# A change to a kernel

A Trainium2 kernel in raw Bass. Each change is traced through the code before it is run; then its result is given, and at the end why.

## The inputs

From the reference program:

~~~python
D_MODEL = 2048
BATCH = 1
SEQ = 256
DEPTH = 1
MEM_LEN = 256
DA_HEADS = 4
DA_HEAD_DIM = 128
DA_V_DIM = 2 * DA_HEAD_DIM
RET_HEADS = 4
RET_QK_DIM = 128
RET_V_DIM = 256
MIX_WIDTH = DA_HEADS * DA_V_DIM + RET_HEADS * RET_V_DIM
COL_SIZES = (
    DA_HEADS * 2 * DA_HEAD_DIM,
    DA_HEADS * 2 * DA_HEAD_DIM,
    DA_HEADS * DA_V_DIM,
    RET_HEADS * RET_QK_DIM,
    RET_HEADS * RET_QK_DIM,
    RET_HEADS * RET_V_DIM,
    RET_HEADS * RET_V_DIM,
)
IN_COLS = sum(COL_SIZES)
XATTN_HEADS = 4
XATTN_HEAD_DIM = D_MODEL // XATTN_HEADS
D_FF = ((8 * D_MODEL + 3 * 256 - 1) // (3 * 256)) * 256
BLOCK = 128
CHUNK = 128
NORM_EPS = 1e-6
NEG_INF = -1e30
HEAD_DIM = 128
N_Q_HEADS = 8
N_KV_HEADS = 2
GQA_GROUP = N_Q_HEADS // N_KV_HEADS
ATTN_WIDTH = N_Q_HEADS * HEAD_DIM
KV_WIDTH = N_KV_HEADS * HEAD_DIM
WINDOW = 128
SPAN = BLOCK + 2 * WINDOW
N_BUCKETS = 32
MAX_DISTANCE = 128
POOL_SIZES = (2, 4, 8, 16)
N_POOL_GROUPS = len(POOL_SIZES)
POOL_WIDTH = D_MODEL // 2
def setup_inputs(seed=0):
    out = dict(first_inputs(seed))
    for name, value in second_inputs(seed + 1).items():
        if name != "x":
            out[name + "_2"] = value
    return out
def setup_inputs(seed=0):
    import zlib
    import numpy as np
    out = dict(_drawn_inputs(seed))
    spreads = {}
    factors = {'lambda_q1': 6.964,
     'da_subln_g': 5.821,
     'norm_x_g': 8.0,
     'norm_mem_g': 8.0,
     'norm_ffn_g': 4.614,
     'norm_f_g': 2.869,
     'rel_bias_table_2': 8.0,
     'b_ada_2': 2.758,
     'pre_norm_g_2': 8.0,
     'post_norm_g_2': 41.553,
     'attn_sink_2': 8.0,
     'pool_scale_2': 24.238,
     'w_branch_attn_2': 3.903,
     'b_merge_2': 64.0}
    for name, (base, spread) in spreads.items():
        noise = np.random.default_rng([zlib.crc32(name.encode()), seed]).standard_normal(out[name].shape)
        drawn = base * np.exp(spread * noise) if base else spread * noise
        out[name] = __import__('jax').numpy.asarray(drawn.astype(out[name].dtype))
    for name, factor in factors.items():
        out[name] = (out[name] * factor).astype(out[name].dtype)
    return out
~~~

## The kernel

This version passes the check below. Parts that the changes do not touch are left out, as marked.

~~~python
import math
from collections import deque, namedtuple
from contextlib import ExitStack
import numpy as np
import concourse.bass as bass
from concourse import mybir
F32 = mybir.dt.float32
F32R = mybir.dt.float32r
ALU = mybir.AluOpType
ACT = mybir.ActivationFunctionType
AX_X = mybir.AxisListType.X
D = 2048
S = 256
P = 128
PW = 512
EPS = 1e-6
NEG = -1e30
# ... lines 18 to 23 stand in the diff
def shape_constants():
    p = np.arange(P)
    ident = np.eye(P, dtype=np.float32)
# ... lines 27 to 39 left out
    mg = np.zeros((P, 4, 2, S), np.float32)
# ... lines 41 to 55 left out
    return {"c_ident": ident, "c_bias": bias.reshape(P, -1), "c_dec": dec.reshape(P, -1),
            "c_mg": mg.reshape(P, -1), "c_oh": oh}
def layouts(v):
    rows = [v["norm_mix_g"][0], v["norm_x_g"][0], v["norm_mem_g"][0], v["norm_ffn_g"][0], v["pre_norm_g_2"][0],
            v["da_subln_g"][0], v["pool_scale_2"][0], v["b_ada_2"][0][0:D], v["b_ada_2"][0][D:2 * D]]
    return {"columns": np.concatenate([np.asarray(r).reshape(-1, P) for r in rows]).T,
            "x_t": np.asarray(v["x"])[0].T, "mem_t": np.asarray(v["mem"])[0].T}
Panel = namedtuple("Panel", "kind i w col rows stagger")
Step = namedtuple("Step", "p half n tiles made end")
MEANS = ("x", "d0", "d1", "d2", "d3", "e0", "e1", "e2", "e3", "r2", "mem", "r3", "rr0", "rr1", "out0", "out1")
ROOTS = ("x", "d0", "d1", "d2", "d3", "e0", "e1", "e2", "e3", "r2", "mem", "r3", "rr0", "r10", "rr1", "r11",
         "out0", "out1")
SIGNALS = (
    "raw0", "raw1", "raw2", "raw3", "raw_first", "hi", "lo", "lo_pool", "half", "t0_end", "ada",
    "t0_full", "t1_full", "t0_free", "t1_free", "a0_full", "a1_full", "a0_free", "a1_free",
# ... lines 71 to 77 stand in the diff
    "sig", "d_nm", "d_exp", "d_aa", "c_nm", "c_p", "tbx", "w_nm", "w_exp", "w_r", "mg_sum", "mg_sig", "mg_a",
    "x_new", "gf_x", "hs0", "hs1", "mod_act", "mod_dve", "mod_hi", "mod0", "mod1", "shift", "scale", "x_out",
    "rows", "last_act", "last_pool", "prod", "dve", "act",
)
class Bank:
    def __init__(self, ap, full, free):
        self.ap, self.full, self.free, self.fills = ap, full, free, {}
    def fill(self, what):
        assert what not in self.fills
        self.fills[what] = len(self.fills)
        return self.fills[what]
    def n(self, what):
        return self.fills[what] + 1
# ... lines 91 to 93 left out
    def start(self, job):
        self.queue.append(job)
# ... lines 96 to 103 left out
def pause(n):
    for _ in range(n):
        yield
def panel_table(a):
    def rows(version, n, first=0):
        return tuple((j * PW, (version, first + j)) for j in range(n))
    w_in, w_o, w2 = a["w_in"][0], a["w_o"][0], a["w_in_2"][0]
    x, mem, mod = rows("x", 4), rows("mem", 4), rows("mod", 4)
    table = [Panel(kind, i, w_in, col, x, None) for kind, i, col in (
        ("tq", 0, 0), ("tq", 1, 1024), ("v", 0, 2048), ("tq", 2, 512), ("tq", 3, 1536), ("v", 1, 2560),
        ("tq", 4, 3072), ("tq", 5, 3584), ("v", 2, 4096), ("rg", 0, 5120), ("v", 3, 4608), ("rg", 1, 5632))]
# ... lines 115 to 150 stand in the diff
        self.base, n = [], 0
        for p in panels:
            self.base.append(n)
            n += 2 * len(p.rows)
# ... lines 155 to 157 left out
        kv = self.index["kv", 0]
        self.pool_halves = range(self.base[kv], self.end[kv])
        self.items, self.item_of, self.ada_before = [], [], {}
        self._items()
        last, before, lies = {}, {}, {}
        for i, p in enumerate(panels):
            for j, (_, key) in enumerate(p.rows):
                last[key] = self.base[i] + 2 * j + 2
# ... lines 166 to 169 left out
        self.free = {key: last[before[key]] if key in before else 0 for key in last}
    def _steps(self):
        steps, done = [], 0
        for i, p in enumerate(self.panels):
# ... lines 174 to 177 left out
            for h, tiles in order:
                made = min(done + HALVES, self.total)
                done += 1 in tiles
                steps.append(Step(i, h, self.base[i] + h, tiles, made, h == n - 1))
        return steps
    def _items(self):
        early = [(g, k) for g in range(2) for k in range(16)]
        late = [(2, k) for k in range(16)]
        count, ada = 0, []
        for i, p in enumerate(self.panels):
            for kc in range(len(p.rows)):
                self.ada_before[len(self.item_of)] = ada
# ... lines 190 to 196 stand in the diff
        assert not early and not late and not ada
    def lo_count(self, n):
# ... lines 199 to 201 left out
def build_program(nc, a, out):
    with ExitStack() as ctx:
        def sb(name, shape, dt=F32):
            return ctx.enter_context(nc.sbuf_tensor(name, shape, dt))
        s = {name: ctx.enter_context(nc.semaphore(f"s_{name}")) for name in SIGNALS}
        raw = sb("raw", [P, RAWS, 2048])
# ... lines 208 to 224 stand in the diff
            if len(dims) == 2:
                ap = ap.rearrange("p (a b) -> p a b", a=dims[0])
            return ap
        ps = [ctx.enter_context(nc.psum_tensor(f"ps{i}", [P, 512], F32)) for i in range(8)]
        T = [Bank(ps[4 + b], s[f"t{b}_full"], s[f"t{b}_free"]) for b in range(2)]
        A = [Bank(ps[6 + b], s[f"a{b}_full"], s[f"a{b}_free"]) for b in range(2)]
        panels = panel_table(a)
        stream = Stream(panels)
        index = stream.index
        def bank_of(p, t):
            return ps[2 * (p % 2) + t]
        def ev(p, t):
            return s[f"ev{p % 2}{t}"], p // 2 + 1
# ... lines 238 to 244 stand in the diff
        root_col = {name: z(2) for name in ROOTS}
        ss_x, ss_2, ss_3, ss_m, ssf, ssg, sso = (z(8) for _ in range(7))
        ss_d, ss_e = [z(2) for _ in range(4)], [z(2) for _ in range(4)]
        sums = {name: z(2) for name in ("x", "r2", "r3", "mem", "out0", "out1")}
# ... lines 249 to 253 left out
        d_nm, d_rs, d_rr, d_cf = ([z(4) for _ in range(4)] for _ in range(4))
        c_nm, c_nms, c_rs, c_rr = ([z(2) for _ in range(4)] for _ in range(4))
        w_nm, w_nm2, w_rs, w_es, w_tot, w_rr = ([z(2) for _ in range(8)] for _ in range(6))
        def gcols(key, j):
            return [G[:, VEC_ROWS[key] + 4 * j + k:VEC_ROWS[key] + 4 * j + k + 1] for k in range(4)]
        CB, TQ, QT, KT = region(0, 6), region(6, 4, 2, PW), region(10, 4, 4, S), region(14, 4, 4, S)
        V = [region(18, 4, 2, PW), region(32, 4, 2, PW)]
# ... lines 261 to 267 stand in the diff
        TQ2, XKT, XV = region(36, 4, 2, PW), region(0, 16, 16, S), region(16, 16, 2, D)
        PC, PTC, QTC = region(32, 2, 2, S), region(34, 2, 2, S), region(40, 4, 4, S)
        GF, ACC = region(0, 8), [region(8, 8), region(32, 8)]
        ZG, SG2, HH = region(16, 4, 2, PW), region(20, 4, 2, PW), region(24, 4, 2, PW)
        OH, VR, TBX = region(40, 2), region(42, 2), region(44, 0.5)
        TMP, HS = [region(16, 2), region(18, 2)], [region(k, 2) for k in (20, 22, 28, 30)]
        KV, TQ3, QT3 = region(0, 4, 2, PW), region(4, 4, 2, PW), region(8, 4, 4, S)
        KT3, PT3, BH = region(12, 2, 2, S), region(14, 2, 2, S), region(16, 8)
# ... lines 276 to 285 stand in the diff
        memT_v = a["mem_t"].rearrange("(k p) s -> p k s", p=P)
        ada_v = a["w_ada_2"][0].rearrange("(p k) n -> p k n", k=16)
        out_v = out[0].rearrange("(t p) n -> p t n", p=P)
        merge_cols = [b * D + n * PW for n in range(4) for b in range(2)]
        first_order, second_order = ((0, 0), (1, 0)), ((0, 1), (1, 1), (2, 0), (2, 1), (3, 0), (3, 1))
        mod_order = first_order + second_order
        def hs_of(j, t):
            return HS[mod_order.index((j, t)) % 4]
        def hs_done(j, t):
            return s[f"hs{j % 2}"], 2 * (j // 2) + t + 1
        def tmp_before(j, t):
            n = mod_order.index((j, t))
# ... lines 298 to 311 left out
        def tensor_program(e):
            jobs = Jobs()
            met = set()
            def take(bank, label):
                n = bank.fill(label)
                if n:
                    e.wait_ge(bank.free, n)
# ... lines 319 to 325 left out
            def wait_panel(p):
                for t in range(2):
                    e.wait_ge(*ev(p, t))
            def wait_ready(version, c, tiles):
# ... lines 330 to 333 left out
                elif version == "xo":
                    e.wait_ge(A[1].free, A[1].n(f"xo{c}"))
                elif version == "mod":
                    for t in tiles:
                        e.wait_ge(s[f"mod{t}"], c + 1)
                else:
                    e.wait_ge(T[1].free, T[1].n(f"{version}{c}"))
            def to_stationary(label, src):
                for b in range(2):
                    turn(b, label, src)
                    yield
# ... lines 345 to 418 left out
            def cross_head(h, p):
# ... lines 420 to 443 left out
                wait_panel(index["xv", h])
# ... lines 445 to 461 left out
            def column_sums(g):
                yield
                e.wait_ge(s["ada"], 16 * (g + 1))
                for b in range(4):
                    bank = T[b % 2]
                    take(bank, f"acc{g}_{b}")
                    for k in range(4):
                        ins = e.transpose(bank.ap[:, k * P:(k + 1) * P],
                                          ACC[g][:, (4 * b + k) * P:(4 * b + k + 1) * P], ident[:, :])
                    ins.then_inc(bank.full, 1)
                    if b == 1:
                        yield
                yield
# ... lines 475 to 533 left out
            def pool_job(i):
                wg = WG.rearrange("p (g n) -> p g n", g=4)
                mg = MG_.rearrange("p (g t n) -> p g t n", g=2, t=2)
                wait_panel(index["pu", i])
                e.wait_ge(s["mg"], 16 * (i + 1))
# ... lines 539 to 550 left out
                for t in range(2):
                    take(A[t], f"pp{i}")
                    for gl in range(2):
                        for c in range(2):
                            ins = e.matmul(A[t].ap[:, gl * S:(gl + 1) * S], PLT[:, 2 * gl + c, t * 128:(t + 1) * 128],
# ... lines 556 to 559 left out
                    e.wait_ge(A[t].free, A[t].n(f"pp{i}"))
                yield from to_stationary(f"yp{i}", Y)
# ... lines 562 to 571 stand in the diff
                    take(bank, f"gr{j}")
                    e.matmul(bank.ap[:, :], ones[:, :], ACG[:, j * PW:(j + 1) * PW], start=True,
                             stop=True).then_inc(bank.full, 1)
                    yield
            def begin(p, t):
# ... lines 577 to 583 left out
                elif kind == "rg":
                    jobs.start(ret_pair(i, index["v", 2 + i]))
# ... lines 586 to 597 left out
                elif kind == "e" and i == 3:
                    jobs.start(pause(2))
# ... lines 600 to 606 left out
                    jobs.start(turn_q3(i, p))
                elif kind == "ga":
# ... lines 609 to 614 stand in the diff
                if panels[p].kind == "o" and panels[p].i == 3:
                    jobs.start(mem_split(c))
                    if c == 3:
                        jobs.start(pause(4))
                        jobs.start(turn_x("hx3", 3, p))
            e.wait_ge(s["ones"], 1)
            for _ in range(WARM):
                e.matmul(A[1].ap[:, 0:P], ones[:, :], ones[:, :], start=True, stop=True)
            for job in (pause(1), pause(1), pause(5), pause(4)):
                jobs.start(job)
            made = 0
            for st in stream.steps:
# ... lines 627 to 634 stand in the diff
                key = panel.rows[c][1]
                if (key, st.tiles) not in met:
                    met.add((key, st.tiles))
                    wait_ready(*key, st.tiles)
                e.wait_ge(s["lo_pool" if st.n in stream.pool_halves else "lo"], stream.lo_count(st.n))
                if st.half == 0 and st.p >= 2:
                    for t in st.tiles:
                        e.wait_ge(*ev(st.p - 2, t))
# ... lines 643 to 664 left out
        def scalar_program(e):
# ... lines 666 to 668 left out
            def done(ins, name):
                count[name] += 1
                ins.then_inc(s[name], 1)
                return count[name]
# ... lines 673 to 677 left out
            def split(bank, b, label, key, cols=None):
                hi = two(hi_lo(key)[0], b)
                e.wait_ge(bank.full, bank.n(label))
                if b == 0 and stream.free[key]:
                    e.wait_ge(s["half"], stream.free[key])
                if cols is None:
                    ins = e.activation(hi, bank.ap[:, :], ACT.Copy)
                else:
                    for k in range(2):
                        sl = slice(k * 256, k * 256 + 256)
                        ins = e.activation(hi[:, sl], bank.ap[:, sl], ACT.Copy, scale=cols[2 * b + k])
                st_count[label, b] = done(ins, "st_hi")
            def to_stationary(label, key, cols=None):
                for b in range(2):
                    split(T[b], b, label, key, cols)
                    yield
# ... lines 694 to 696 left out
            def wait_sum(p, t):
                if panels[p].stagger == "last" and t == 0:
                    e.wait_ge(s["t0_end"], 1 if panels[p].kind == "e" else 2)
                else:
                    e.wait_ge(s["half"], stream.end[p])
            def wait_panel(p):
                for t in range(2):
                    e.wait_ge(*ev(p, t))
            def scaled(p, dst, root):
                wait_sum(p, 0)
                e.wait_ge(s["r"], root_n(root))
                e.activation(dst[:, 0, :], bank_of(p, 0)[:, :], ACT.Copy,
                             scale=root_col[root][:, 0:1]).then_inc(ev(p, 0)[0], 1)
            def plain(p, dst):
                wait_sum(p, 0)
                e.activation(dst[:, 0, :], bank_of(p, 0)[:, :], ACT.Copy).then_inc(ev(p, 0)[0], 1)
            sg_before = {}
            def sigmoids(p, sg, name, root):
                wait_sum(p, 0)
                if name in sg_before:
                    e.wait_ge(*ev(sg_before[name], 1))
# ... lines 718 to 723 left out
            def split_x(j):
                hi, _ = hi_lo(("x", j))
# ... lines 726 to 789 left out
            def split_mem(j):
                hi, _ = hi_lo(("mem", j))
                e.wait_ge(s[f"mt_t{j}"], 16)
                e.wait_ge(s["half"], stream.free["mem", j])
# ... lines 794 to 829 left out
            def down2(p, j):
                for t in range(2):
                    c = 4 * t + j
                    xs = X[:, t, j * PW:(j + 1) * PW]
                    e.wait_ge(*ev(p, t))
# ... lines 835 to 837 left out
            def scale_chunk(j, t):
                e.wait_ge(s["r"], root_n(f"rr{t}"))
                before = mod_order.index((j, t)) - 4
                if before >= 0:
                    jb, tb = mod_order[before]
                    e.wait_ge(T[1].full, T[1].n(f"mod{jb}{tb}"))
                done(e.activation(hs_of(j, t), X[:, t, j * PW:(j + 1) * PW], ACT.Copy,
                                  scale=root_col[f"rr{t}"][:, t:t + 1]), "hs1")
            def last_down(p, t):
                xs, x3 = X[:, t, 3 * PW:], HH[:, t, :]
                e.wait_ge(*ev(p, t))
# ... lines 849 to 860 left out
            def modulated(j, t, following):
# ... lines 862 to 869 left out
                if before:
                    e.wait_ge(s[f"mod{before[1]}"], before[0] + 1)
                for k in range(2):
                    c, sl = 4 * j + k, slice(k * P, (k + 1) * P)
# ... lines 874 to 878 left out
                e.wait_ge(s["half"], stream.free["mod", j])
# ... lines 880 to 902 left out
            def window_group(g):
                for hl in range(4):
                    yield from window_head(4 * g + hl)
                yield from to_stationary(f"ya{g}", ("ya", g))
            def pool_job(i):
# ... lines 908 to 912 left out
                yield
                yield from to_stationary(f"yp{i}", ("yp", i), gcols("pscale", i))
# ... lines 915 to 921 stand in the diff
            def out_square(p, j, t):
                wait_sum(p, t)
                square(bank_of(p, t)[:, :], sso[:, 4 * t + j:4 * t + j + 1], "sqo")
            def last_out(p, t):
                out_square(p, 3, t)
                e.wait_ge(s["r"], root_n(f"out{t}"))
                e.wait_ge(*ev(p, t))
                o = OO[3][:, t, :]
                done(e.activation(o, o, ACT.Copy, scale=root_col[f"out{t}"][:, 0:1]), "last_act")
            def begin(p, t):
# ... lines 932 to 983 left out
                elif kind == "gp":
                    sigmoids(p, SG3, "g3", None)
# ... lines 986 to 991 stand in the diff
                    for tt in range(2):
                        out_square(p, i, tt)
                elif kind == "out":
                    last_out(p, t)
            def after(p, c):
                if panels[p].kind == "o" and panels[p].i == 3:
                    jobs.start(split_mem(c))
                    if c == 3:
                        jobs.start(mem_stats())
                        jobs.start(turn_x("hx3", ("hx", 3), gcols("nx", 3)))
            made = 0
            def make(upto):
# ... lines 1004 to 1009 stand in the diff
                        e.wait_ge(s["raw_first"], 16)
                    else:
# ... lines 1012 to 1016 left out
            squares[:] = "act", done(e.activation(junk[:, 0:4], mhalf, ACT.Copy), "act")
            e.dma_start(G[:, 0:VEC_N], a["columns"]).then_inc(s["cols"], 16)
            e.dma_start(ident[:, :], a["c_ident"]).then_inc(s["ident"], 16)
            for _ in split_x(0):
                make(2)
            for _ in split_x(1):
# ... lines 1023 to 1035 left out
        def vector_program(e):
# ... lines 1037 to 1039 left out
            def done(ins, name="dve"):
                count[name] += 1
                ins.then_inc(s[name], 1)
                return count[name]
# ... lines 1044 to 1052 left out
            def split(bank, b, label, key, cols=None):
# ... lines 1054 to 1057 left out
                else:
                    for k in range(2):
                        sl = slice(k * 256, k * 256 + 256)
                        ins = e.scalar_tensor_tensor(lo[:, sl], bank.ap[:, sl], cols[2 * b + k],
                                                     hi[:, sl].bitcast(F32), ALU.mult, ALU.subtract)
                ins.then_inc(bank.free, 1)
            def to_stationary(label, key, cols=None):
                for b in range(2):
                    split(T[b], b, label, key, cols)
                    yield
# ... lines 1068 to 1070 left out
            def wait_sum(p, t):
                if panels[p].stagger == "last" and t == 0:
                    e.wait_ge(s["t0_end"], 1 if panels[p].kind == "e" else 2)
                else:
                    e.wait_ge(s["half"], stream.end[p])
            def took(ins, p, t):
                ins.then_inc(ev(p, t)[0], 1)
# ... lines 1078 to 1094 left out
            def residual(p, j):
                wait_sum(p, 1)
                for t in range(2):
                    xs = X[:, t, j * PW:(j + 1) * PW]
                    took(e.tensor_tensor(xs, bank_of(p, t)[:, :], xs, ALU.add), p, t)
# ... lines 1100 to 1103 left out
                    done(e.scalar_tensor_tensor(lo[:, k, :], XT[j][:, k, :], gcols("mix", j)[k],
                                                hi[:, k, :].bitcast(F32), ALU.mult, ALU.subtract), "x_lo")
# ... lines 1106 to 1133 left out
            def diff_head(h, hl):
# ... lines 1135 to 1137 left out
                for i in range(2):
                    e.wait_ge(A[i].full, A[i].n(f"ds{h}"))
                    e.scalar_tensor_tensor(PR[:, i, :], A[i].ap[:, 0:384], 128.0 ** -0.5, head_cb[:, h, :], ALU.mult,
                                           ALU.add).then_inc(A[i].free, 1)
# ... lines 1142 to 1150 left out
                for q, sl in ((0, slice(0, 128)), (1, slice(128, 384))):
                    first = done(e.tensor_scalar(AA[:, sl], PR[:, 0, sl], rr[:, q:q + 1], None, ALU.mult))
# ... lines 1153 to 1171 left out
            def ret_pair(pr):
# ... lines 1173 to 1179 left out
                e.wait_ge(*ev(index["rg", pr], 1))
# ... lines 1181 to 1204 left out
                mean("mem", sums["mem"], 2, D, by_tile(ss_m))
# ... lines 1206 to 1228 left out
            def rel_rows():
# ... lines 1230 to 1233 left out
                for _ in range(4):
                    yield
            def add_ada(item):
                _, g, k = stream.items[item]
                acc, src = (ACC + [ACG])[g], raw[:, item % RAWS, :]
                if g == 0 and k == 0:
                    e.wait_ge(s["csilu"], 1)
                e.wait_ge(s[f"raw{item % RAWS}"], 16 * (item // RAWS + 1))
                if k == 0:
                    done(e.tensor_scalar(acc, src, csilu[:, 0:1], None, ALU.mult), "ada")
# ... lines 1244 to 1251 stand in the diff
                for b in range(4):
                    bank, label = T[b % 2], f"acc{g}_{b}"
                    e.wait_ge(bank.full, bank.n(label))
                    e.tensor_reduce(dst[:, 4 * b:4 * b + 4], bank.ap.rearrange("p (k n) -> p k n", k=4), AX_X,
                                    ALU.add).then_inc(bank.free, 1)
                    if b == 1:
                        yield
                e.wait_ge(T[1].free, T[1].n(f"acc{g}_3"))
                r0 = VEC_ROWS["b" + key]
                ins = e.tensor_tensor(dst, dst, G[:, r0:r0 + 16], ALU.add)
                if key == "scale":
                    after_own(done(ins))
                    ins = e.scalar_tensor_tensor(dst, dst, 1.0, G[:, 64:80], ALU.add, ALU.mult)
# ... lines 1265 to 1277 stand in the diff
                    yield
            def up(p, i):
                wait_sum(p, 1)
                for t in range(2):
                    e.wait_ge(*ev(index["g", i], t))
                    took(e.scalar_tensor_tensor(HH[:, t, :], bank_of(p, t)[:, :], root_col["r3"][:, t:t + 1],
                                                ZG[:, t, :], ALU.mult, ALU.mult), p, t)
            def down2(p, j):
                residual(p, j)
# ... lines 1287 to 1290 left out
            def scale_chunk(j, t):
                e.wait_ge(s["r"], root_n(f"rr{t}"))
                before = mod_order.index((j, t)) - 4
                if before >= 0:
                    jb, tb = mod_order[before]
                    e.wait_ge(T[1].full, T[1].n(f"mod{jb}{tb}"))
                done(e.tensor_scalar(hs_of(j, t), X[:, t, j * PW:(j + 1) * PW], root_col[f"rr{t}"][:, t:t + 1], None,
                                     ALU.mult), "hs0")
            def last_down(p, t):
# ... lines 1300 to 1303 left out
                e.wait_ge(*ev(p, t))
# ... lines 1305 to 1324 left out
            def modulated(j, t, following):
# ... lines 1326 to 1331 left out
                if before:
                    e.wait_ge(s[f"mod{before[1]}"], before[0] + 1)
# ... lines 1334 to 1338 left out
                e.wait_ge(s["mod_hi"], mod_order.index((j, t)) + 1)
# ... lines 1340 to 1355 left out
            def window_head(g, hl):
                h = 4 * g + hl
                flat = SS[hl % 2].rearrange("p a b -> p (a b)")
                e.wait_ge(s[f"bh{g}"], 128)
                e.wait_ge(A[0].full, A[0].n(f"ws{h}"))
                e.scalar_tensor_tensor(flat, A[0].ap[:, :], 128.0 ** -0.5, BH[:, hl * 512:(hl + 1) * 512], ALU.mult,
                                       ALU.add).then_inc(A[0].free, 1)
# ... lines 1363 to 1378 left out
            def window_group(g):
                e.wait_ge(*ev(index["ga", g], 1))
                for hl in range(4):
                    yield from window_head(g, hl)
                yield from to_stationary(f"ya{g}", ("ya", g))
            def pool_job(i):
                yield
                yield
                for t in range(2):
                    e.wait_ge(*ev(index["gp", i], t))
# ... lines 1389 to 1391 left out
                yield from to_stationary(f"yp{i}", ("yp", i), gcols("pscale", i))
            def merge_gate(p, i):
# ... lines 1394 to 1414 stand in the diff
            def out_product(p, j, t):
                e.wait_ge(s["sqo"], 2 * j + t + 1)
                took(e.tensor_tensor(OO[j][:, t, :], bank_of(p, t)[:, :], ACG[:, j * PW:(j + 1) * PW], ALU.mult), p, t)
            def last_out(p, t):
                e.wait_ge(s["sqo"], 6 + t + 1)
                root = f"out{t}"
                mean(root, sums[root][:, 0:1], 1, D, sso[:, 4 * t:4 * t + 4])
                out_product(p, 3, t)
                e.wait_ge(s["r"], root_n(root))
                for j in range(3):
                    o, xs = OO[j][:, t, :], X[:, t, j * PW:(j + 1) * PW]
                    done(e.scalar_tensor_tensor(o, o, root_col[root][:, 0:1], xs, ALU.mult, ALU.add), "prod")
            def begin(p, t):
# ... lines 1428 to 1459 left out
                elif kind == "xo":
                    residual(p, i)
                    if i == 3:
                        e.wait_ge(s["sq3"], 8)
                        mean("r3", sums["r3"], 2, D, by_tile(ss_3))
                    jobs.start(to_stationary(f"hf{i}", ("hf", i), gcols("nffn", i)))
# ... lines 1466 to 1468 left out
                    gate(p, ZG, SG2, "r3")
                elif kind == "u":
# ... lines 1471 to 1477 stand in the diff
                    down2(p, i)
                elif kind == "e":
                    last_down(p, t)
                elif kind == "kv":
                    plain(p, KV)
                    jobs.start(pause(1))
# ... lines 1484 to 1493 left out
                    jobs.start(pool_job(i))
                elif kind == "m":
# ... lines 1496 to 1501 stand in the diff
                elif kind == "out" and i < 3:
                    e.wait_ge(s["rows"], 4)
# ... lines 1504 to 1507 left out
            def after(p, c):
                if panels[p].kind == "o" and panels[p].i == 3:
                    jobs.start(split_mem(c))
                    if c == 3:
                        jobs.start(mem_stats())
                        jobs.start(to_stationary("hx3", ("hx", 3), gcols("nx", 3)))
# ... lines 1514 to 1545 left out
        def pool_program(e):
# ... lines 1547 to 1559 left out
            def low_parts(upto):
                while made[0] < upto:
                    n = stream.pool_halves[made[0]]
                    made[0] += 1
                    src = raw[:, stream.item_of[n] % RAWS, n % 2 * 1024:(n % 2 + 1) * 1024]
# ... lines 1565 to 1567 left out
            def load_bias(g):
                for hl in range(4):
                    for t in range(2):
                        src = bass.AP(scratch.tensor, (4 * g + hl) * P * 512 + 256 - 128 * t, [[511, P], [1, S]])
                        e.dma_start(BH[:, (2 * hl + t) * S:(2 * hl + t + 1) * S], src).then_inc(s[f"bh{g}"], 16)
            def load_pool(i):
                e.dma_start(WG.rearrange("p (g n) -> p g n", g=4), a["w_pool_group_2"][0][2 * i:2 * i + 2]
                            .rearrange("g (k p) n -> p (g k) n", p=P)).then_inc(s["wg"], 16)
# ... lines 1576 to 1582 stand in the diff
            e.wait_ge(s["raw3"], 16)
            for j in range(4):
                e.dma_start(X[:, :, j * PW:(j + 1) * PW], x_v[:, :, j * PW:(j + 1) * PW]).then_inc(s[f"x{j}"], 16)
            e.dma_start(CB, a["c_bias"]).then_inc(s["attn_bias"], 16)
            for i, k in enumerate(("lambda_q1", "lambda_k1", "lambda_q2", "lambda_k2")):
                e.dma_start(lam_rows[:, i, :], a[k][0].partition_broadcast(P)).then_inc(s["lam"], 16)
            e.dma_start(ccol, a["c_2"][0].rearrange("(p k) -> p k", k=16)).then_inc(s["c"], 16)
            e.dma_start(sink, a["attn_sink_2"][0].partition_broadcast(P)).then_inc(s["sink"], 16)
# ... lines 1591 to 1599 left out
            e.wait_ge(s["half"], stream.base[index["o", 1]] + 4)
# ... lines 1601 to 1610 left out
            e.wait_ge(s["half"], stream.end[index["g", 0]])
            e.dma_start(GF, a["norm_f_g"].partition_broadcast(P)).then_inc(s["norm_f"], 16)
# ... lines 1613 to 1620 left out
            e.wait_ge(s["half"], stream.end[index["kv", 0]])
# ... lines 1622 to 1627 left out
            e.wait_ge(s["dots"], 2)
            e.wait_ge(s["half"], stream.end[index["gp", 0]])
# ... lines 1630 to 1645 stand in the diff
            for t in range(2):
                root_of(f"out{t}", 1)
                o, xs = OO[3][:, t, :], X[:, t, 3 * PW:]
                e.wait_ge(s["last_act"], t + 1)
                e.wait_ge(s["x_out"], 8)
                e.tensor_tensor(o, o, xs, ALU.add).then_inc(s["last_pool"], 1)
        def sync_program(e):
            def load(i):
                slot, kind = i % RAWS, stream.items[i][0]
                if i >= RAWS:
                    wait_taken(i - RAWS)
                if kind == "w":
                    _, p, kc = stream.items[i]
                    r0, col = panels[p].rows[kc][0], panels[p].col
                    src = panels[p].w[r0:r0 + PW, col:col + PW].rearrange("(k p) n -> p k n", p=P)
                    dst = raw[:, slot, :].rearrange("p (k n) -> p k n", k=4)
                else:
                    _, g, k = stream.items[i]
# ... lines 1664 to 1669 left out
            def wait_taken(i):
                if stream.items[i][0] == "ada":
                    _, g, k = stream.items[i]
                    e.wait_ge(s["ada"], 16 * g + k + 1)
                else:
                    n = half_of[i]
                    e.wait_ge(s["lo_pool" if n in stream.pool_halves else "lo"], stream.lo_count(n))
# ... lines 1677 to 1682 left out
            for t in range(2):
                for j in range(4):
# ... lines 1685 to 1688 left out
                    e.dma_start(out_v[:, t, j * PW:(j + 1) * PW], OO[j][:, t, :]).then_inc(s["out"], 16)
# ... lines 1690 to 1693 left out
        def _(e):
            tensor_program(e)
        @block.scalar
        def _(e):
            scalar_program(e)
        @block.vector
        def _(e):
            vector_program(e)
        @block.gpsimd
        def _(e):
            pool_program(e)
        @block.sync
        def _(e):
# ... lines 1707 to 1720 left out
~~~

## The check

Each version is built for the chip and then run in the instruction-level simulator with its race detector on. The run must end, and the outputs must be finite and agree with the reference within bounds. A version can fail by a data race, a semaphore race, a deadlock, NaN or inf, wrong values, a read of memory that it has not written, or a refusal by the build. The simulator fills memory that was never written with NaN and refuses most reads of bytes that still belong to an earlier tile.

## Change 1, to the kernel above

~~~diff
--- before.py
+++ after.py
@@ -18,6 +18,7 @@
 RAWS = 4
 HALVES = 4
 WARM = 18
+ZCOLS = 460
 VEC_ROWS = {"mix": 0, "nx": 16, "nmem": 32, "nffn": 48, "pre": 64, "subln": 80, "pscale": 82,
             "bshift": 90, "bscale": 106}
 VEC_N = 122
@@ -71,7 +72,7 @@
     "ev00", "ev01", "ev10", "ev11",
     "cols", "ident", "xt0", "xt1", "xt2", "xt3", "x0", "x1", "x2", "x3", "lam", "c", "sink", "tbl", "attn_bias",
     "decay", "mt_t0", "mt_t1", "mt_t2", "mt_t3", "mt0", "mt1", "norm_f", "onehot", "rel", "bh0", "bh1", "wg", "mg",
-    "b_merge", "b_gate", "gain0", "gain1", "out",
+    "b_merge", "b_gate0", "b_gate1", "gain0", "gain1", "out",
     "mhalf", "ones", "tbl_zero", "nlam", "dots", "edots", "sub", "nsink", "csig", "csilu", "ms", "r",
     "x_sq", "d_sq", "e_sq", "sq2", "m_sq", "sq3", "sqf", "sqg", "sqo",
     "x_hi", "x_lo", "mem_hi", "mem_lo", "st_hi",
@@ -115,36 +116,28 @@
     for kind, w, met in (("o", w_o, rows("mix", 4)), ("xk", a["w_xk"][0], mem), ("xv", a["w_xv"][0], mem),
                          ("xq", a["w_xq"][0], rows("hx", 4)), ("xo", a["w_xo"][0], rows("xo", 4))):
         table += [Panel(kind, j, w, j * PW, met, None) for j in range(4)]
-    for first, n, down in ((0, 6, "d"), (6, 5, "e")):
+    for first, n, down in ((0, 4, "d"), (4, 4, "d"), (8, 3, "e")):
         for i in range(first, first + n):
             table.append(Panel("g", i, a["w_gate"][0], i * PW, rows("hf", 4), None))
             table.append(Panel("u", i, a["w_up"][0], i * PW, rows("hf", 4), None))
         h = tuple((i * PW, ("h", i)) for i in range(first, first + n))
-        table += [Panel(down, j, a["w_down"][0], j * PW, h, "last" if (down, j) == ("e", 3) else None)
+        done = first if down == "d" else 0
+        table += [Panel(down, done + j, a["w_down"][0], j * PW, h, "last" if (down, j) == ("e", 3) else None)
                   for j in range(4)]
     table += [Panel("kv", 0, w2, 1024, mod, "first")]
     table += [Panel(kind, i, w2, col, mod, None) for kind, i, col in (
         ("q", 0, 0), ("ga", 0, 1536), ("q", 1, 512), ("ga", 1, 2048), ("pu", 0, 2560), ("gp", 0, 3584),
         ("pu", 1, 3072), ("gp", 1, 4096))]
-    for group in ((0,), (1,), (2, 3)):
-        for n in group:
-            table += [Panel("m", 2 * n + b, a["w_merge_2"][0], b * D + n * PW, mod, None) for b in range(2)]
-        for n in group:
-            table.append(Panel("ba", n, a["w_branch_attn_2"][0], n * PW, rows("ya", 2), None))
-            table.append(Panel("bp", n, a["w_branch_pool_2"][0], n * PW, rows("yp", 2), None))
+    table += [Panel("m", 2 * n + b, a["w_merge_2"][0], b * D + n * PW, mod, None) for n in range(4) for b in range(2)]
+    for n in range(4):
+        table.append(Panel("ba", n, a["w_branch_attn_2"][0], n * PW, rows("ya", 2), None))
+        table.append(Panel("bp", n, a["w_branch_pool_2"][0], n * PW, rows("yp", 2), None))
     table += [Panel("out", j, a["w_out_2"][0], j * PW, rows("mg", 4), "last" if j == 3 else None) for j in range(4)]
     return table
 def place_of(version, c):
-    if version in ("x", "hx", "hf", "mod"):
+    if version in ("x", "hx", "hf", "mod", "mg"):
         return "a", c
-    if version in ("mix", "mem", "xo", "ya"):
-        return "b", c
-    if version == "yp":
-        return "b", 2 + c
-    if version == "h":
-        i = c if c < 6 else c - 6
-        return ("b", i) if i < 4 else ("c", i - 4)
-    return ("c", c) if c < 2 else ("a", c - 2)
+    return "b", 2 + c if version == "yp" else c % 4
 class Stream:
     def __init__(self, panels):
         self.panels, self.index = panels, {(p.kind, p.i): i for i, p in enumerate(panels)}
@@ -190,7 +183,7 @@
                 self.item_of += [len(self.items)] * 2
                 self.items.append(("w", i, kc))
                 count, ada = count + 1, []
-                for todo, first in ((early, self.index["g", 0] + 1), (late, self.index["m", 2])):
+                for todo, first in ((early, self.index["g", 0] + 1), (late, self.index["m", 1])):
                     if todo and i >= first and count % 2 == 0:
                         ada.append(len(self.items))
                         self.items.append(("ada", *todo.pop(0)))
@@ -208,17 +201,15 @@
         whi = sb("whi", [P, HALVES, 1024], F32R)
         wlo = sb("wlo", [P, HALVES, 1024], F32R)
         at = {"a": (sb("ah", [P, 16, S], F32R), sb("al", [P, 16, S], F32R)),
-              "b": (sb("bh", [P, 16, S], F32R), sb("bl", [P, 16, S], F32R)),
-              "c": (sb("ch", [P, 8, S], F32R), sb("cl", [P, 8, S], F32R))}
+              "b": (sb("bh", [P, 16, S], F32R), sb("bl", [P, 16, S], F32R))}
         X = sb("X", [P, 2, D])
-        FR = sb("FR", [P, 45 * 256])
+        FR = sb("FR", [P, 178 * 64])
         ident = sb("ident", [P, P])
         ones = sb("ones", [P, P])
         G = sb("G", [P, P])
-        Z = sb("Z", [P, 640])
-        junk = sb("junk", [P, 512])
+        Z = sb("Z", [P, ZCOLS])
+        junk = sb("junk", [P, 512], mybir.dt.bfloat16)
         tbl = sb("tbl", [P, 8])
-        BB = sb("bb", [P, 512])
         scratch = nc.dram_tensor("rel_bias_rows", [8, P, 512], F32, kind="Internal").ap()
         def region(kb, size, *dims):
             ap = FR[:, int(kb * 256):int((kb + size) * 256)]
@@ -238,7 +229,7 @@
         zcol = [0]
         def z(n):
             zcol[0] += n
-            assert zcol[0] <= 640
+            assert zcol[0] <= ZCOLS
             return Z[:, zcol[0] - n:zcol[0]]
         mhalf = z(4)
         mean_col = {name: z(2) for name in MEANS}
@@ -261,7 +252,7 @@
         PR, AA, AAT = region(22, 3, 2, 384), region(25, 1.5), region(26.5, 1.5)
         MX, GR, SG = region(28, 4, 2, PW), region(36, 4, 2, PW), region(40, 4, 2, PW)
         head_cb = CB.rearrange("p (h n) -> p h n", h=4)
-        lam_rows = BB[:, :].rearrange("p (a b) -> p a b", a=4)
+        lam_rows = region(36, 2, 4, P)
         XT = [region(6 + 4 * j, 4, 4, S) for j in range(4)]
         MTT = [region(16 + 4 * j, 4, 4, S) for j in range(4)]
         MT = [region(32, 4, 2, PW), region(40, 4, 2, PW)]
@@ -276,10 +267,12 @@
         SS = [region(24, 2, 2, S), region(26, 2, 2, S)]
         SG3, GS, Y = region(28, 4, 2, PW), [region(32, 4, 2, PW), region(36, 4, 2, PW)], region(40, 4, 2, PW)
         PLT, WG, MG_ = region(8, 4, 4, S), region(16, 4), region(20, 4)
-        SIG = [region(k, 4, 2, PW) for k in (0, 12, 24, 28)]
-        MGT = [region(32, 4, 2, PW), region(36, 4, 2, PW)]
-        ACG, BG, PG = region(16, 8), region(4, 8), [region(40, 2), region(42, 2)]
-        OO = [region(k, 4, 2, PW) for k in (0, 12, 24, 28)]
+        SIG = [region(4 * k, 4, 2, PW) for k in range(8)]
+        MGT = SIG[::2]
+        BB = [region(24, 2)] * 6 + [region(40, 2)] * 2
+        ACG, PG = region(32, 8), [region(40, 2), region(42, 2)]
+        BG = [region(k, 2) for k in (4, 6, 12, 14)]
+        OO = [SIG[k] for k in (0, 2, 4, 7)]
         x_v = a["x"][0].rearrange("(t p) n -> p t n", p=P)
         mem_v = a["mem"][0].rearrange("(t p) n -> p t n", p=P)
         xT_v = a["x_t"].rearrange("(k p) s -> p k s", p=P)
@@ -562,10 +555,8 @@
             def turn_merged(n):
                 yield
                 e.wait_ge(s["mg_a"], 2 * (n + 1))
-                yield from to_stationary(f"mg{n}", MGT[n % 2])
+                yield from to_stationary(f"mg{n}", MGT[n])
             def gate_rows():
-                yield
-                yield
                 e.wait_ge(s["ada"], 48)
                 for j in range(4):
                     bank = A[j % 2]
@@ -609,6 +600,8 @@
                     jobs.start(window_group(i))
                 elif kind == "gp":
                     jobs.start(pool_job(i))
+                elif kind == "ba" and i == 2:
+                    jobs.start(gate_rows())
                 elif kind == "bp":
                     jobs.start(turn_merged(i))
             def after(p, c):
@@ -627,8 +620,8 @@
                 for n in range(made, st.made):
                     for item in stream.ada_before.get(n, ()):
                         _, g, k = stream.items[item]
-                        if k == 15:
-                            jobs.start(gate_rows() if g == 2 else column_sums(g))
+                        if g < 2 and k == 15:
+                            jobs.start(column_sums(g))
                 made = st.made
                 panel = panels[st.p]
                 c, hf = st.half // 2, st.half % 2
@@ -915,7 +908,7 @@
             def merge_gate(p, i):
                 for t in range(2):
                     e.wait_ge(*ev(p, t))
-                    done(e.activation(SIG[i % 4][:, t, :], SIG[i % 4][:, t, :], ACT.Sigmoid), "mg_sig")
+                    done(e.activation(SIG[i][:, t, :], SIG[i][:, t, :], ACT.Sigmoid), "mg_sig")
             def turn_merged(n):
                 yield
                 yield from to_stationary(f"mg{n}", ("mg", n))
@@ -986,6 +979,8 @@
                     jobs.start(pool_job(i))
                 elif kind == "m":
                     merge_gate(p, i)
+                elif kind == "ba" and i == 2:
+                    jobs.start(pause(4))
                 elif kind == "bp":
                     jobs.start(turn_merged(i))
                 elif kind == "out" and i < 3:
@@ -1004,6 +999,10 @@
                 nonlocal made
                 while made < upto:
                     n, made = made, made + 1
+                    for item in stream.ada_before.get(n, ()):
+                        _, g, k = stream.items[item]
+                        if g < 2 and k == 15:
+                            jobs.start(pause(3))
                     i = stream.item_of[n]
                     h = n % 2
                     if n == 1:
@@ -1244,8 +1243,8 @@
                 else:
                     e.wait_ge(s["ada"], 16 * g + k)
                     done(e.scalar_tensor_tensor(acc, src, csilu[:, k:k + 1], acc, ALU.mult, ALU.add), "ada")
-                if k == 15:
-                    jobs.start(gate_rows() if g == 2 else column_sums(g))
+                if g < 2 and k == 15:
+                    jobs.start(column_sums(g))
             def column_sums(g):
                 dst, key = ((shift, "shift"), (scale, "scale"))[g]
                 yield
@@ -1265,13 +1264,11 @@
                 done(ins, key)
                 yield
             def gate_rows():
-                yield
-                yield
-                e.wait_ge(s["b_gate"], 16)
                 for j in range(4):
                     sl, bank = ACG[:, j * PW:(j + 1) * PW], A[j % 2]
+                    e.wait_ge(s[f"b_gate{j // 2}"], 32)
                     e.wait_ge(bank.full, bank.n(f"gr{j}"))
-                    e.tensor_tensor(sl, bank.ap[:, :], BG[:, j * PW:(j + 1) * PW], ALU.add).then_inc(bank.free, 1)
+                    e.tensor_tensor(sl, bank.ap[:, :], BG[j], ALU.add).then_inc(bank.free, 1)
                     e.wait_ge(bank.free, bank.n(f"gr{j}"))
                     e.wait_ge(s[f"gain{j % 2}"], 16 * (j // 2 + 1))
                     done(e.tensor_tensor(sl, sl, PG[j % 2], ALU.mult), "rows")
@@ -1394,21 +1391,21 @@
                 wait_sum(p, 1)
                 e.wait_ge(s["b_merge"], 16 * (i + 1))
                 for t in range(2):
-                    took(e.tensor_tensor(SIG[i % 4][:, t, :], bank_of(p, t)[:, :], BB[:, :], ALU.add), p, t)
+                    took(e.tensor_tensor(SIG[i][:, t, :], bank_of(p, t)[:, :], BB[i], ALU.add), p, t)
             def branch_attn(p, n):
                 wait_sum(p, 1)
                 e.wait_ge(s["mg_sig"], 4 * n + 2)
                 for t in range(2):
-                    took(e.tensor_tensor(MGT[n % 2][:, t, :], bank_of(p, t)[:, :], SIG[(2 * n) % 4][:, t, :], ALU.mult),
+                    took(e.tensor_tensor(MGT[n][:, t, :], bank_of(p, t)[:, :], SIG[2 * n][:, t, :], ALU.mult),
                          p, t)
             def branch_pool(p, n):
-                sg = SIG[(2 * n + 1) % 4]
+                sg = SIG[2 * n + 1]
                 wait_sum(p, 1)
                 e.wait_ge(s["mg_sig"], 4 * n + 4)
                 for t in range(2):
                     took(e.tensor_tensor(sg[:, t, :], bank_of(p, t)[:, :], sg[:, t, :], ALU.mult), p, t)
                     e.wait_ge(*ev(p, t))
-                    done(e.tensor_tensor(MGT[n % 2][:, t, :], MGT[n % 2][:, t, :], sg[:, t, :], ALU.add), "mg_a")
+                    done(e.tensor_tensor(MGT[n][:, t, :], MGT[n][:, t, :], sg[:, t, :], ALU.add), "mg_a")
             def turn_merged(n):
                 yield
                 yield from to_stationary(f"mg{n}", ("mg", n))
@@ -1471,7 +1468,7 @@
                     up(p, i)
                     jobs.start(to_stationary(f"h{i}", ("h", i)))
                 elif kind == "d":
-                    residual(p, i)
+                    residual(p, i % 4)
                 elif kind == "e" and i < 3:
                     if i == 0:
                         e.wait_ge(s["norm_f"], 16)
@@ -1496,6 +1493,8 @@
                     merge_gate(p, i)
                 elif kind == "ba":
                     branch_attn(p, i)
+                    if i == 2:
+                        jobs.start(gate_rows())
                 elif kind == "bp":
                     branch_pool(p, i)
                     jobs.start(turn_merged(i))
@@ -1576,7 +1575,7 @@
                 e.dma_start(MG_, a["c_mg"][:, i * 1024:(i + 1) * 1024]).then_inc(s["mg"], 16)
             def load_merge_bias(i):
                 c = merge_cols[i]
-                e.dma_start(BB[:, :], a["b_merge_2"][0][c:c + PW].partition_broadcast(P)).then_inc(s["b_merge"], 16)
+                e.dma_start(BB[i], a["b_merge_2"][0][c:c + PW].partition_broadcast(P)).then_inc(s["b_merge"], 16)
             def load_gain(j):
                 e.dma_start(PG[j % 2], a["post_norm_g_2"][0][j * PW:(j + 1) * PW]
                             .partition_broadcast(P)).then_inc(s[f"gain{j % 2}"], 16)
@@ -1630,16 +1629,16 @@
             load_merge_bias(0)
             e.wait_ge(A[1].full, A[1].n("pp0"))
             load_pool(1)
-            for i in range(1, 3):
+            for i in range(1, 8):
                 e.wait_ge(*ev(index["m", i - 1], 1))
                 load_merge_bias(i)
-            e.wait_ge(T[1].full, T[1].n("yp1"))
-            e.dma_start(BG, a["b_ada_2"][0][2 * D:3 * D].partition_broadcast(P)).then_inc(s["b_gate"], 16)
+            e.wait_ge(*ev(index["m", 7], 1))
             for j in range(2):
                 load_gain(j)
-            for i in range(3, 8):
-                e.wait_ge(*ev(index["m", i - 1], 1))
-                load_merge_bias(i)
+            for j in range(4):
+                e.wait_ge(s["mg_a"], 2 * (j // 2 + 1))
+                c = 2 * D + j * PW
+                e.dma_start(BG[j], a["b_ada_2"][0][c:c + PW].partition_broadcast(P)).then_inc(s[f"b_gate{j // 2}"], 16)
             for j in range(2):
                 e.wait_ge(s["rows"], j + 1)
                 load_gain(j + 2)
~~~

### Trace

1. The diff, hunk by hunk.
 - `ZCOLS = 460` caps Z; it was 640.
 - `b_gate` becomes `b_gate0`, `b_gate1`.
 - `panel_table`: g/u groups of 4, 4, 3; `d` indices 0..7; all eight `m` panels before all `ba`/`bp`.
 - `place_of`: buffer "c" goes; `mg` lies in "a", `h` in "b" at `c % 4`.
 - `_items`: late ada items start at panel m1.
 - Buffers: `ch`/`cl` and `bb` go, FR becomes 178*64 floats, Z shrinks, `junk` is bf16.
 - `lam_rows` moves to FR 36-38 KB. SIG becomes eight tiles at 0-32; MGT, BB, ACG, BG and OO are re-placed.
 - Tensor, scalar, vector: `gate_rows` starts at ba2 with no leading yields; scalar gets `pause(3)` and `pause(4)`; `residual(p, i % 4)`.
 - Pool: merge biases in one loop, then gains, then four gate-bias pieces.

2. Space and bounds. 178*64 = 11392 floats is 44.5 KB. The last region is `TBX = region(44, 0.5)`, ending at 44.5*256 = 11392, so it fits exactly. Everything else shrinks.

3. Does Z still fit under 460? Printed: mhalf 4, means 32, roots 36, seven z(8) 56, ss_d and ss_e 16, sums 12, d 64, c 32, w 96, total 348. That leaves 112 for lines 249-253, which are left out. Five 16-wide columns and two 8-wide sinks would make 96, so 112 is plausible. Undecided.

4. `junk` as bf16. The printed use is `e.activation(junk[:, 0:4], mhalf, ACT.Copy)`, an SBUF write of a narrower type, which is legal. The Trainium skill's page on ScalarE activation tables says the accumulator adds the fp32 results, so sums of squares would not be rounded by a narrow elementwise output. A reader of `junk` would matter; no printed line reads it.

5. Panels. D_FF = 17151//768*256 = 22*256 = 5632 = 11*512, so 4+4+3 is right. The `d` indices are 0-3 and 4-7, unique in `index`; `col` is `j * PW` and the residual uses `i % 4`, so both passes add to the same X columns. `e` reads h8..h10.

6. Does h4 overwrite h0 too early? h4 goes to b0. `last["h",0]` ends as base[d3]+2, and split waits `stream.free[key]` on `half`. u4 comes after d3 on tensor, so the wait is met. h8 follows d7 likewise. hf stays in "a" through u10; mod overwrites it later. ya takes b0, b1 and yp b2, b3 after the `e` panels. mg0..3 overwrite mod in "a": mod0 is last read in m7, and mg0 is split only after bp0. No cycle.

7. Ada counts. Early: 32 items at one per two row groups need 64 groups. From u0 there are u0..u3 with g1..g3 (7 panels), d0-3 (4), then g4 u4 g5 u5 g6: 16 panels, well before `e`. Late: m1..m7 give 28 groups, 14 items; ba0 and bp0 have two rows each, giving the last 2. `assert not early and not late` holds, and k = 15 is consumed before ba2's job.

8. Does ACG (32-40) get overwritten while GS[1] (36-40) is alive? The first late item follows row group 1 of m1, so it is processed around the first steps of m1. `pool_job(1)` starts on vector at the end of gp1, eight steps earlier, and yields twice before its t loop. If the preceding job is not backed up, GS[1] has been read by then. Both are vector work. The job body and queue are partly left out; the margin is several steps.

9. `lam_rows` at 36-38 holds 4*128 floats, 2 KB, which matches. Next writer there is GR, for rg0, panel 9. The dot products feed nlam, which diff head 0 (around v0, panel 2) should need. MX ends at 36 and V[1] at 36; XT covers 6-22. No overlap before rg0 appears.

10. SIG against older tenants. SIG[0] covers KV, as before. SIG[1] covers TQ3, already consumed by the pool job's matmuls. SIG[2] (8-12) covers PLT, written at m2, about 24 steps after gp1; vector's pool job needs the pp1 results for Y first. SIG[3] (12-16) is now written at m3, later than the old m1. SIG[4] and SIG[5] cover WG and MG_, dead after pp1. SIG[7] covers SG3, consumed by gp1.

11. BB[0..5] at 24-26 share bytes with SS[0], used by window head 6. Can `load_merge_bias(0)` land on a live SS[0]? It follows `half >= stream.end[index["gp",0]]`. `load_pool(0)` must be earlier on that queue, since `load_pool(1)` is printed after; it overwrites BH's 22-24, head 7's bias. In the checked version head 7's vector read therefore precedes it, and head 6's vector work precedes that. Head 6's tensor reads fall before the gp0 half count unless the window jobs lag. Line 1622-1627 and the head's tensor body are left out, so this closes by strong inference.

12. BB reuse. Trip i=1 waits `ev(m,0)` t=1, incremented by vector after both reads; trip 5 waits m4; trips 6 and 7 use 40-42, after m5 and m6. SIG[6] (24-28) is written at m6 with BB[6] elsewhere, and BB[5] was read at m5. Y (40-44) was turned for yp1 long before; vector waits the T banks of yp1 before it reaches m5. `b_merge` rises 16 per load, each load after the prior value was consumed.

13. Gate. After m7, gains load into 40-44; BB[7] has been read by then. BG[0], BG[1] fill SIG[1] (4-8) after `mg_a >= 2`, when both bp0 adds have read it; BG[2], BG[3] fill SIG[3] (12-16) after `mg_a >= 4`. Each `b_gate` semaphore takes two DMAs and is waited at 32, the full sum. Vector's gate starts after ba2, when mg_a is already 4, so pool is not blocked. Gains 2 and 3 wait `rows` 1 and 2, and vector's j = 2 waits 32 on gain0.

14. Merge arithmetic in place. `mg_sig` at 4n+2 covers m(2n), at 4n+4 covers m(2n+1). MGT[n] = SIG[2n], so ba multiplies in place and bp adds SIG[2n+1]. With all m first, nothing is reused before its merge.

15. OO = SIG 0, 2, 4, 7. The first three were MGT[0..2], transposed before out0 finishes since vector waited those T banks. SIG[7] is read last in bp3. MGT[3] is SIG[6], not an OO tile. ACG (32-40) and OO do not meet.

16. Jobs. `column_sums` yields 3 on tensor and scalar now pauses 3; the gate yields 4 on tensor and scalar pauses 4. The turn of mg is 3 on each engine. Vector's `rows >= 4` wait at out0 comes about 20 steps after ba2, with the gate needing 4, so vector does not wait on itself.

17. Weighing. No printed line yields a fault. The riskiest new access is the BB[0] DMA into SS[0]'s bytes, closed by the gp0 `half` wait together with the ordering that `load_pool(0)` needs. The Z cap, the ACG-over-GS timing and hidden uses of `junk` remain as smaller risks. The forecast is a pass, with a race as the next candidate.

Verdict before the run: it passes the check (chance of passing: 78 in 100).

### Result

The version passed the check. It also gave the right result on a Trainium2 chip.

## Why change 1 passed

A near version failed with a semaphore race:

~~~text
SemaphoreRace: DVE (I-16366) waits for semaphore $153 s_b_gate >= 32, which can be met by Pool (I-16663) (incremented it to 16), Pool (I-16665) (incremented it to 32) and also by Pool (I-16667) (incremented it to 48), Pool (I-16669) (incremented it to 64): on hardware the wait may pass after either.
~~~

From that version to this one:

~~~diff
--- before.py
+++ after.py
@@ -73,5 +73,5 @@
     "cols", "ident", "xt0", "xt1", "xt2", "xt3", "x0", "x1", "x2", "x3", "lam", "c", "sink", "tbl", "attn_bias",
     "decay", "mt_t0", "mt_t1", "mt_t2", "mt_t3", "mt0", "mt1", "norm_f", "onehot", "rel", "bh0", "bh1", "wg", "mg",
-    "b_merge", "b_gate", "gain0", "gain1", "out",
+    "b_merge", "b_gate0", "b_gate1", "gain0", "gain1", "out",
     "mhalf", "ones", "tbl_zero", "nlam", "dots", "edots", "sub", "nsink", "csig", "csilu", "ms", "r",
     "x_sq", "d_sq", "e_sq", "sq2", "m_sq", "sq3", "sqf", "sqg", "sqo",
@@ -1267,5 +1267,5 @@
                 for j in range(4):
                     sl, bank = ACG[:, j * PW:(j + 1) * PW], A[j % 2]
-                    e.wait_ge(s["b_gate"], 32 * (j // 2 + 1))
+                    e.wait_ge(s[f"b_gate{j // 2}"], 32)
                     e.wait_ge(bank.full, bank.n(f"gr{j}"))
                     e.tensor_tensor(sl, bank.ap[:, :], BG[j], ALU.add).then_inc(bank.free, 1)
@@ -1639,5 +1639,5 @@
                 e.wait_ge(s["mg_a"], 2 * (j // 2 + 1))
                 c = 2 * D + j * PW
-                e.dma_start(BG[j], a["b_ada_2"][0][c:c + PW].partition_broadcast(P)).then_inc(s["b_gate"], 16)
+                e.dma_start(BG[j], a["b_ada_2"][0][c:c + PW].partition_broadcast(P)).then_inc(s[f"b_gate{j // 2}"], 16)
             for j in range(2):
                 e.wait_ge(s["rows"], j + 1)
~~~

The easiest place to break was the gate bias. Pool issues four DMAs into `BG[0]` to `BG[3]`. The second pair waits only `mg_a >= 4`, and both `bp1` adds have raised it before vector reaches `gate_rows` after `ba2`. Nothing makes the second pair wait for vector's wait on the first or for the first pair's increments, so all four can be in flight together.

The near version put all four on `s_b_gate` and waited `32 * (j // 2 + 1)`. Its message says DVE (I-16366), waiting for 32, could be met by Pool I-16663 and I-16665, and also by I-16667 and I-16669. The count does not say which pair landed, so vector could add a `BG` piece not yet loaded. The differing lines give each pair its own semaphore, `b_gate0` and `b_gate1`. Each wait, `e.wait_ge(s[f"b_gate{j // 2}"], 32)`, is then the full sum of its two DMAs.

The rule comes from the message, and the Trainium skill's DMA page agrees: a shared count can be filled by a later DMA's early completions. `b_merge` shares one semaphore safely, because each later load waits for `m`'s `ev`, which vector increments after consuming the previous bias.

The trace in hindsight. The forecast was right. Step 13 decided it: two DMAs per `b_gate` semaphore, waited at 32, their full sum. It was ranked below the `BB[0]` risk, though the near version failed there.

Step 9 has a false number: "MX ends at 36". `MX` is `region(28, 4, 2, PW)`, so it ends at 32; the non-overlap stands.

Steps 3, 4, 8 and 11 rested on left-out lines: the remaining Z columns, other uses of `junk`, the pool job's body, and the order of `load_pool(0)`. The result settles that Z fits under 460 and that the checker finds no race over `ACG` or `BB[0]`. It also settles that bf16 `junk` is accepted, with values inside the bounds; the chip run gave the right result.

To carry over. When a change splits one load into several DMAs counted on one semaphore, check whether each later DMA's increment is ordered after the wait for the earlier ones, or after the increments which that wait counts. If it is ordered after neither, check that each wait is for the full sum of a semaphore that only its own DMAs increment.
